# A change to a kernel

A Trainium2 kernel in raw Bass. Each change is traced through the code before it is run; then its result is given, and at the end why.

## The inputs

From the reference program:

~~~python
D_MODEL = 1024
BATCH = 1
SEQ = 1024
DEPTH = 1
CHUNK = 64
CONV_DIM = 512
CONV_WIDTH = 31
SB_HEADS = 8
SB_HEAD_DIM = 64
SB_DIM = SB_HEADS * SB_HEAD_DIM
Q_BLOCK = 128
N_BRANCH = 2
PEER_HEADS = 8
PEER_KEY_DIM = 256
PEER_HALF = PEER_KEY_DIM // 2
N_KEYS = 128
N_EXPERTS = N_KEYS * N_KEYS
PEER_TOPK = 16
TOKEN_BLOCK = 128
LN_EPS = 1e-5
DEEPNORM_ALPHA = (2.0 * DEPTH) ** 0.25
DEEPNORM_BETA = (8.0 * DEPTH) ** -0.25
COL_CONV = 0
COL_Q = COL_CONV + 2 * CONV_DIM
COL_K = COL_Q + SB_DIM
COL_V = COL_K + SB_DIM
COL_GATE = COL_V + SB_DIM
IN_COLS = COL_GATE + N_BRANCH * D_MODEL
kernel_name = "hybrid_conv_stickbreak_peer_deepnorm"
_drawn_inputs = setup_inputs
def setup_inputs(seed: int = 0) -> dict:
    key = jax.random.key(seed)
    ks = jax.random.split(key, 24)
    L, D = DEPTH, D_MODEL
    f32 = jnp.float32
    nrm = lambda k, shape, s: jax.random.normal(k, shape, f32) * s
    x = jax.random.normal(ks[0], (BATCH, SEQ, D), f32)
    w_in = nrm(ks[1], (L, D, IN_COLS), D ** -0.5)
    col_scale = jnp.ones((IN_COLS,), f32).at[COL_V:COL_GATE].set(DEEPNORM_BETA)
    w_in = w_in * col_scale
    b_in = nrm(ks[2], (L, IN_COLS), 0.02)
    conv_w_dw = nrm(ks[3], (L, CONV_WIDTH, CONV_DIM), CONV_WIDTH ** -0.5)
    conv_b_dw = nrm(ks[4], (L, CONV_DIM), 0.02)
    conv_ln_g = 1.0 + nrm(ks[5], (L, CONV_DIM), 0.02)
    conv_ln_b = nrm(ks[6], (L, CONV_DIM), 0.02)
    conv_w_pw2 = nrm(ks[7], (L, CONV_DIM, D), DEEPNORM_BETA * CONV_DIM ** -0.5)
    conv_b_pw2 = nrm(ks[8], (L, D), 0.02)
    sb_w_o = nrm(ks[9], (L, SB_DIM, D), DEEPNORM_BETA * SB_DIM ** -0.5)
    w_out = nrm(ks[10], (L, D, D), DEEPNORM_BETA * D ** -0.5)
    b_out = nrm(ks[11], (L, D), 0.02)
    ln1_g = 1.0 + nrm(ks[12], (L, D), 0.02)
    ln1_b = nrm(ks[13], (L, D), 0.02)
    peer_w_q = nrm(ks[14], (L, D, PEER_HEADS * PEER_KEY_DIM), D ** -0.5)
    peer_keys_1 = nrm(ks[15], (L, PEER_HEADS, N_KEYS, PEER_HALF), PEER_HALF ** -0.5)
    peer_keys_2 = nrm(ks[16], (L, PEER_HEADS, N_KEYS, PEER_HALF), PEER_HALF ** -0.5)
    peer_u = nrm(ks[17], (L, N_EXPERTS, D), D ** -0.5)
    peer_v = nrm(ks[18], (L, N_EXPERTS, D), DEEPNORM_BETA)
    ln2_g = 1.0 + nrm(ks[19], (L, D), 0.02)
    ln2_b = nrm(ks[20], (L, D), 0.02)
    return {"x": x, "w_in": w_in, "b_in": b_in,
            "conv_w_dw": conv_w_dw, "conv_b_dw": conv_b_dw,
            "conv_ln_g": conv_ln_g, "conv_ln_b": conv_ln_b,
            "conv_w_pw2": conv_w_pw2, "conv_b_pw2": conv_b_pw2,
            "sb_w_o": sb_w_o, "w_out": w_out, "b_out": b_out,
            "ln1_g": ln1_g, "ln1_b": ln1_b,
            "peer_w_q": peer_w_q, "peer_keys_1": peer_keys_1, "peer_keys_2": peer_keys_2,
            "peer_u": peer_u, "peer_v": peer_v,
            "ln2_g": ln2_g, "ln2_b": ln2_b}
def setup_inputs(seed=0):
    import zlib
    import numpy as np
    out = dict(_drawn_inputs(seed))
    spreads = {}
    factors = {'b_in': 3.204,
     'conv_b_dw': 3.484,
     'conv_ln_g': 4.199,
     'conv_ln_b': 4.323,
     'conv_b_pw2': 2.834,
     'ln2_g': 2.836,
     'ln2_b': 2.949}
    for name, (base, spread) in spreads.items():
        noise = np.random.default_rng([zlib.crc32(name.encode()), seed]).standard_normal(out[name].shape)
        drawn = base * np.exp(spread * noise) if base else spread * noise
        out[name] = __import__('jax').numpy.asarray(drawn.astype(out[name].dtype))
    for name, factor in factors.items():
        out[name] = (out[name] * factor).astype(out[name].dtype)
    return out
~~~

## The kernel

This version passes the check below. Parts that the changes do not touch are left out, as marked.

~~~python
import math
from contextlib import ExitStack
import concourse.bass as bass
from concourse import mybir
F32 = mybir.dt.float32
F32R = mybir.dt.float32r
BF16 = mybir.dt.bfloat16
U32 = mybir.dt.uint32
ALU = mybir.AluOpType
ACT = mybir.ActivationFunctionType
AX_X = mybir.AxisListType.X
P = 128
D = 1024
S = 1024
KD = D // P
NB = S // P
HALF = 512
# ... lines 18 to 20 left out
PAD = TAPS - 1
HEADS = 8
DH = 64
PAIRS = HEADS // 2
PH = 8
NKEY = 128
# ... lines 27 to 32 left out
BLK = 4
QUAD = 32
# ... lines 35 to 56 left out
UNITS = [(p, b) for p in range(PAIRS) for b in range(BLK, NB)]
NU = len(UNITS)
GROUP = 4
TURNS = NB * PH
# ... lines 61 to 70 left out
def width(n):
    return (NB - UNITS[n][1]) * P
# ... lines 73 to 105 left out
def build(nc, xT_d, x_d, w_proj_d, w_v_d, w_mix_d, w_out_d, slabs_d, uv_d, cols_d, bv_d,
          b_out_d, ln1_g_d, ln1_b_d, ln2_g_d, ln2_b_d, out_d):
    ctx = ExitStack()
    with ctx:
# ... lines 110 to 193 left out
        kq_late = at(24, 2, NB, P)
# ... lines 195 to 203 left out
        ln2_b_bc = at(188, D)
        pre2 = at(192, D)
        onehot = at(196, TOPK, 2 * TOPK)
        onehot_row = at(196, HALF)
        cand = at(198, TOPK, TOPK)
        diag = at(199, DIAGS, QUAD)
# ... lines 210 to 214 left out
        two_eyes = at(203.5, 2 * P)
        ident = two_eyes[:, 0:P]
        quad_eye = at(204.5, QUAD)
# ... lines 218 to 241 left out
        ps = ctx.enter_context(nc.psum_tensor("ps", [P, 8, HALF], F32))
# ... lines 243 to 320 left out
        odd_copied = sem("odd_copied")
        merged = sem("merged")
# ... lines 323 to 326 left out
        out_ready = sem("out_ready")
# ... lines 328 to 330 left out
        stored = sem("stored")
# ... lines 332 to 366 left out
        def row_of(pb):
            return ((pb + BLK) % NB) * P
        @block.sync
        def _(sp_eng):
# ... lines 371 to 387 left out
            def load_conv(c, j):
# ... lines 389 to 392 left out
                src = w_proj_d[2 * c + j, :, :].rearrange("p (a b) -> p a b", b=HALF)
                sp_eng.dma_start(kT[:, 2 * j:2 * j + 2, 0:HALF], src).then_inc(wconv_in[j], 16)
# ... lines 395 to 416 left out
            sp_eng.dma_start(x_in[0], x_d[row_of(0):row_of(0) + P, :]).then_inc(x_loaded, 16)
# ... lines 418 to 425 left out
            def load_x(pb):
                sp_eng.wait_ge(x1_ready, pb)
                sp_eng.dma_start(x_in[pb // BLK], x_d[row_of(pb):row_of(pb) + P, :]).then_inc(x_loaded, 16)
            def store_out(pb):
                sp_eng.wait_ge(out_ready, pb + 1)
                sp_eng.dma_start(out_d[row_of(pb):row_of(pb) + P, :], pre2).then_inc(stored, 16)
            def load_w_late(m):
                if m >= 2:
                    sp_eng.wait_ge(branch_late, m - 1)
                sp_eng.dma_start(w_mix_late[m % 2], w_mix_d[m, :, :]).then_inc(wgate_in[m % 2], 16)
            def load_part(i):
                if i >= 4:
                    sp_eng.wait_ge(part_done, i - 3)
                if i < 2 * PAIRS:
                    src = w_proj_d[(3 * CC + i) if i < PAIRS else (2 * CC + i - PAIRS), :, :]
                else:
                    k = 2 * (i - 2 * PAIRS)
                    src = w_v_d[:, k:k + 2, :]
                sp_eng.dma_start(w_part[i % 4], src).then_inc(w_part_in[i % 4], 16)
            def load_xT_late(p):
                sp_eng.wait_ge(z_late, 2 * BLK * (p + 1))
                sp_eng.dma_start(xT_late[:, 2 * p:2 * p + 2, :], xT_d[:, 2 * p:2 * p + 2, 1, :]).then_inc(xT_in[p], 16)
            def load_wout_late(q):
                sp_eng.dma_start(w_out_late[q], w_out_d[:, 2 * q:2 * q + 2, :]).then_inc(w_part_in[q], 16)
            load_slab(0)
            load_x(1)
            load_slab(1)
            load_slab(2)
            load_x(2)
            load_x(3)
            load_slab(3)
            sp_eng.wait_ge(wout_done, BLK)
            sp_eng.dma_start(ln2_g_bc, ln2_g_d.partition_broadcast(P)).then_inc(rows2_in, 16)
            sp_eng.dma_start(ln2_b_bc, ln2_b_d.partition_broadcast(P)).then_inc(rows2_in, 16)
            for i in range(4, LATE_SLAB):
                if i - 4 < 2 * (CC - 1):
                    load_conv((i - 2) // 2, 1 - i % 2)
                load_slab(i)
            sp_eng.wait_ge(y_read, 1)
            load_part(0)
            sp_eng.wait_ge(score_psum, LATE_SLAB)
            for i in range(1, 4):
                load_part(i)
            sp_eng.wait_ge(conv_late_done, CC)
            sp_eng.dma_start(bv_bc, bv_d.partition_broadcast(P)).then_inc(bv_late_in, 16)
            store_out(0)
            for i in range(4, PARTS):
                load_part(i)
            load_xT_late(0)
            store_out(1)
            for p in range(1, PAIRS):
                load_xT_late(p)
            last_unit = PAIRS * BLK - 1
            sp_eng.wait_ge(att_late_done, 2 * last_unit + 2)
            sp_eng.wait_ge(turned_late, 4 * last_unit + 2)
            load_w_late(0)
            sp_eng.wait_ge(turned_late, 4 * last_unit + 4)
            sp_eng.wait_ge(y_read, 2)
            load_w_late(1)
            sp_eng.wait_ge(values_late, 2 * last_unit + 2)
            load_wout_late(0)
            load_w_late(2)
            sp_eng.wait_ge(idx_ready, START + 3 * PH)
            sp_eng.dma_start(x_in[1], x_d[row_of(BLK):row_of(BLK) + P, :]).then_inc(x_loaded, 16)
            sp_eng.dma_start(b_out_bc[1], b_out_d.partition_broadcast(P)).then_inc(rows_late_in, 16)
            sp_eng.dma_start(ln1_g_bc[1], ln1_g_d.partition_broadcast(P)).then_inc(rows_late_in, 16)
            sp_eng.dma_start(ln1_b_bc[1], ln1_b_d.partition_broadcast(P)).then_inc(rows_late_in, 16)
            load_w_late(3)
            load_w_late(4)
            store_out(2)
            load_w_late(5)
            load_w_late(6)
            load_w_late(7)
            sp_eng.wait_ge(branch_late, KD - 1)
            load_wout_late(1)
            sp_eng.wait_ge(gate_late_psum, 2 * KD)
            load_wout_late(2)
            load_wout_late(3)
            load_x(BLK + 1)
            load_x(BLK + 2)
            sp_eng.wait_ge(wout_done, BLK + 3)
            load_slab(LATE_SLAB)
            load_x(BLK + 3)
            load_slab(LATE_SLAB + 1)
            load_slab(LATE_SLAB + 2)
# ... lines 511 to 519 stand in the diff
                pool.sem_inc(s, START)
            for j in range(CC):
                pool.memset(conv_in[:, j, HALF:HALF + PAD], 0.0).then_inc(pad_ready, 1)
            pool.memset(mean_w[1], 1.0 / CONV).then_inc(consts, 1)
            pool.memset(zeros[:, :], 0.0).then_inc(consts, 1)
            pool.memset(two_eyes, 0.0).then_inc(pool_step, 1)
            pool.memset(quad_eye, 0.0).then_inc(pool_step, 1)
            pool.iota(iota_i[:, :], pattern=[[1, TOPK]], base=0, channel_multiplier=0).then_inc(consts, 1)
            def ones_where(tile, n, base):
                return pool.affine_select(out=tile, in_=tile, compare_op=ALU.not_equal, fill=1.0, base=base,
                                          pattern=[[-1, n]], channel_multiplier=1)
            pool.wait_ge(pool_step, 2)
            for r in range(P // QUAD):
                last = ones_where(quad_eye, QUAD, -r * QUAD)
                if r < 3:
                    last.then_inc(pool_step, 1)
                    pool.wait_ge(pool_step, 3 + r)
            last.then_inc(consts, 1)
            ones_where(two_eyes[:, 0:P], P, 0).then_inc(consts, 1)
            ones_where(two_eyes[:, P:2 * P], P, 0).then_inc(consts, 1)
            pool.wait_ge(v_read, BLK)
            pool.memset(starts[:, P:HALF], 0.0).then_inc(starts_ready, 1)
            pool.tensor_copy(starts[:, 0:P], ident).then_inc(starts_ready, 1)
            for k in range(2):
                pool.memset(stick[:, k, 0:1], 0.0).then_inc(stick_zero, 1)
            with pool.Fori(0, TURNS) as t:
                wait_alone(pool, idx_ready, START + t + 1, consts)
                for s in range(TOPK):
                    if s % RING == 0:
                        pool.tensor_copy(idx_now[:, s:s + RING],
                                         idx_f[:, s:s + RING]).then_inc(idx_copied, 1)
                        wait_alone(pool, idx_copied, START + t * 2 + (s // RING + 1), consts)
                    wait_alone(pool, expert_used[s % RING], START + t * 2 + s // RING, consts)
                    pool.indirect_dma_start(
                        out=ring[:, s % RING, :], out_offset=None, in_=uv_d,
                        in_offset=bass.IndirectOffsetOnAxis(ap=idx_now[:, s:s + 1], axis=0),
                    ).then_inc(gathered[s % RING], 16)
        @block.tensor
        def _(pe):
            pe.wait_ge(consts, 6)
            with pe.Fori(0, 4) as it:
                for j in range(4):
                    pe.wait_ge(w1_split, it * 4 + j + 1)
                    pe.wait_ge(psum_read[j], START + it)
                    for k in range(KD):
                        if j == 0:
                            pe.wait_ge(x_split, k + 1)
                        last = split_products(ps[:, 2 * j + 1, :], (w1_hi_r[:, j, k, :], w1_lo_r[:, j, k, :]),
                                              (x_hi_r[:, k, :], x_lo_r[:, k, :]), k == 0, k == KD - 1)
                    last.then_inc(proj_done, 1)
            def value_block(b):
                j = b % 4
                if j % 2 == 1:
                    pe.wait_ge(psum_read[j // 2], START + CC)
                for k in range(KD):
                    if b == BLK:
                        pe.wait_ge(wv_split, k + 1)
                    ts = slice(j * P, (j + 1) * P)
                    last = split_products(ps[:, j, :], (x_hi_r[:, k, ts], x_lo_r[:, k, ts]),
                                          (wv_hi_r[:, k, :], wv_lo_r[:, k, :]), k == 0, k == KD - 1)
                last.then_inc(v_done, 1)
            def conv_mean(h, bank):
                for c in range(CC):
                    last = nc.tensor.matmul(ps[:, bank, :], mean_w[h], conv_h[h][:, c, :], start=(c == 0), stop=(c == CC - 1))
                last.then_inc(mean_done, 1)
            def conv_var(h, bank):
                for c in range(CC):
                    pe.wait_ge(squared, CC * (1 - h) + c + 1)
                    last = nc.tensor.matmul(ps[:, bank, :], mean_w[h], conv_sq[h][:, c, :], start=(c == 0), stop=(c == CC - 1))
                last.then_inc(var_done, 1)
            for b in range(BLK, NB):
                value_block(b)
            pe.wait_ge(psum_read[2], START + CC)
            pe.wait_ge(psum_read[3], START + CC)
            def scores_of(n):
                p, b = UNITS[n]
                w = width(n)
                if n == 0:
                    pe.wait_ge(v_read, 2)
                else:
                    pe.wait_ge(beta_done, 2 * n)
                for hd in range(2):
                    r = slice(hd * DH, (hd + 1) * DH)
                    last = nc.tensor.matmul(ps[:, hd, 0:w], q_early[r, p, (b - BLK) * P:(b - BLK + 1) * P],
                                            kT[r, p, b * P:S], start=True, stop=True, skip_group_check=True)
# ... lines 605 to 617 left out
            def values_of(n):
# ... lines 619 to 626 left out
                for m in range(NB - b):
                    for hd in range(2):
                        r = slice(hd * DH, (hd + 1) * DH)
                        last = nc.tensor.matmul(ps[r, 4 + p % 2, (b - BLK) * P:(b - BLK + 1) * P],
                                                v_block(b + m)[:, p * P + hd * DH:p * P + (hd + 1) * DH],
                                                att_kq[:, 2 * (n % 2) + hd, m * P:(m + 1) * P],
                                                start=(m == 0), stop=(b + m == NB - 1), skip_group_check=True)
                last.then_inc(av_done, 1)
            def gate_group(n):
# ... lines 636 to 639 left out
                for k in range(KD):
                    ws = slice(g * D + k * P, g * D + (k + 1) * P)
# ... lines 642 to 662 left out
            for m in range(KD):
# ... lines 664 to 666 left out
                for y, src in ((0, conv_h[1]), (1, q_early)):
                    for k in range(CC):
                        o = y * HALF + k * P
                        last = nc.tensor.matmul(ps[:, 2 * (m % 3) + y, :], w_branch[:, m % 4, o:o + P],
                                                src[:, k, :], start=(k == 0), stop=(k == CC - 1))
# ... lines 672 to 686 left out
                        last = nc.tensor.matmul(ps[:, bank + h, :], mixT[c][:, j, k, :],
                                                w[:, h * HALF:(h + 1) * HALF],
                                                start=(k == 0), stop=(k == KD - 1))
                if k1 == KD:
                    last.then_inc(wout_done, 1)
            def transposes(pb):
                c, j = pb // BLK, pb % BLK
                bank = (4, 4, 6, 4)[j] if c == 0 else 4 + 2 * (j % 2)
                pe.wait_ge(x1_ready, BLK if pb == 2 else pb + 1)
                if pb == 3:
                    pe.wait_ge(x1T_ready, 2)
                for k in range(KD):
                    last = nc.tensor.transpose(ps_flat[:, bank * HALF + k * P:bank * HALF + (k + 1) * P],
                                               x1[c][:, j, k * P:(k + 1) * P], ident)
                last.then_inc(x1T_psum, 1)
            def queries_block(i):
                c, _ = SLABS[i]
                pe.wait_ge(slab_in, 16 * (i + 1))
                pe.wait_ge(x1T_ready, 1 if c == 0 else BLK + 3)
                if c == 1:
                    pe.wait_ge(score_ready, i)
                w = slab[c][:, 0:KD * 2 * P].rearrange("p (a b) -> p a b", b=2 * P)
                for half in range(2):
                    for k in range(KD):
                        last = nc.tensor.matmul(ps[:, 4, half * P:(half + 1) * P], w[:, k, half * P:(half + 1) * P],
                                                x1T[:, 0, k, :], start=(k == 0), stop=(k == KD - 1))
                last.then_inc(q_psum, 2)
            def queries_chunk(i, half, k0, k1):
                c, _ = SLABS[i]
                j0, j1 = slab_blocks(i)
                if k0 == 0:
                    pe.wait_ge(slab_in, 16 * (i + 1))
                    pe.wait_ge(x1T_ready, BLK * (c + 1))
                    pe.wait_ge(score_ready, i)
                w = slab[c][:, 0:KD * 2 * P].rearrange("p (a b) -> p a b", b=2 * P)
                for k in range(k0, k1):
                    last = nc.tensor.matmul(ps[:, 4 + half, j0 * P:j1 * P], w[:, k, half * P:(half + 1) * P],
                                            x1T[:, j0:j1, k, :], start=(k == 0), stop=(k == KD - 1))
                if k1 == KD:
                    last.then_inc(q_psum, 1)
            def scores(i):
                c, _ = SLABS[i]
                j0, j1 = slab_blocks(i)
                pe.wait_ge(q_ready, 2 * i + 2)
                if i >= 1:
                    pe.wait_ge(score_ready, i)
                if ALONE <= i < LATE_SLAB:
                    pe.wait_ge(glu_late_done, (i - ALONE) // 2 + 1)
                keys = slab[c][:, KD * 2 * P:KD * 2 * P + 2 * NKEY]
                for j in range(j0, j1):
                    for half in range(2):
                        if slab_alone(i):
                            q, out = qT_block[:, half, :], ps[:, 5, half * P:(half + 1) * P]
                        else:
                            o = (j % 2) * 2 * P + half * P
                            q, out = qT_chunk[c][:, half, j * P:(j + 1) * P], ps[:, 6 + j // 2, o:o + P]
                        last = nc.tensor.matmul(out, q, keys[:, half * P:(half + 1) * P], start=True, stop=True,
                                                skip_group_check=True)
                last.then_inc(score_psum, 1)
            def experts(t, g):
                pe.wait_ge(diag_ready, t * TOPK + 2 * g + 2)
                for turn in range(4):
                    s, h = 2 * g + turn // 2, turn % 2
                    cs = slice(D + h * HALF, D + (h + 1) * HALF)
                    for r in range(P // QUAD):
                        out = (r + turn) % 4 * QUAD
                        rows = slice(r * QUAD, (r + 1) * QUAD)
                        last = nc.tensor.matmul(ps[out:out + QUAD, y_bank(t // PH) + turn, :], diag[rows, s % DIAGS, :],
                                                ring[rows, s % RING, cs], start=False, stop=False, skip_group_check=True)
                    if h == 1:
                        last.then_inc(expert_used[s % RING], 1)
            def clear_y(pb):
                if pb <= BLK and pb >= 1:
                    pe.wait_ge(y_read, pb)
                if pb == BLK + 1:
                    pe.wait_ge(score_ready, len(SLABS))
                if pb > BLK + 1:
                    pe.wait_ge(y_read, pb - 1)
                for bank in range(4):
                    nc.tensor.matmul(ps[:, y_bank(pb) + bank, :], zeros[:, 0:P], zeros[:, :], start=True, stop=True,
# ... lines 767 to 777 stand in the diff
                    pe.wait_ge(w_part_in[i % 4], (i // 4 + 1) * 16)
                    if i == 0:
                        pe.wait_ge(xT_part_in, 16)
                        pe.wait_ge(score_ready, LATE_SLAB)
                    if i >= 2:
                        pe.wait_ge(part_read, i - 1)
                w = w_part[i % 4].rearrange("p (a b) -> p a b", b=P)
                for k in range(k0, k1):
                    last = nc.tensor.matmul(ps[:, 4 + i % 2, :], w[:, k, :], xT_part[:, k, :],
                                            start=(k == 0), stop=(k == KD - 1))
                if k1 == KD:
                    last.then_inc(part_done, 1)
            def part_values(k):
                i = 2 * PAIRS + k // 2
                if k % 2 == 0:
                    pe.wait_ge(w_part_in[i % 4], (i // 4 + 1) * 16)
                w = w_part[i % 4].rearrange("p (a b) -> p a b", b=HALF)
                for b in (2, 3, 0, 1):
                    if k == 0 and b == 2:
                        pe.wait_ge(std_done, 2)
                    if k == 0 and b == 0:
                        pe.wait_ge(part_read, 2 * PAIRS)
                    last = nc.tensor.matmul(ps[:, 4 + b, :], xT_part[:, k, b * P:(b + 1) * P], w[:, k % 2, :],
                                            start=(k == 0), stop=(k == KD - 1))
                if k % 2 == 1:
                    last.then_inc(part_done, 1)
            def late_conv_mean():
                pe.wait_ge(conv_late_done, CC)
                pe.wait_ge(consts, 7)
                pe.wait_ge(score_ready, LATE_SLAB)
                conv_mean(0, 6)
            def late_products(c, i):
                k, g = i % KD, i < KD
                if i == 0:
                    pe.wait_ge(score_ready, ALONE + 2 * c)
                if i == 0 and c == 0:
                    pe.wait_ge(xT_part_in, 16)
                    pe.wait_ge(x1T_ready, BLK)
                if k == 0:
                    pe.wait_ge(wconv_in[int(g)], 16 * (c + 1))
                last = nc.tensor.matmul(ps[:, 6 + int(g), :], w_conv[int(g)][k // CC][:, k % CC, :], xT_part[:, k, :],
                                        start=(k == 0), stop=(k == KD - 1))
                if k == KD - 1:
                    last.then_inc(conv_g_psum if g else conv_a_psum, 1)
            def stick_scores(u, hd):
                p, b = late_unit(u)
                w = (NB - b) * P
                if u == 0 and hd == 0:
                    pe.wait_ge(part_read, 2 * PAIRS)
                    pe.wait_ge(values_read, BLK)
                else:
                    pe.wait_ge(tanh_done, 2 * u + hd)
                r = slice(hd * DH, (hd + 1) * DH)
                for c0 in range(0, w, HALF):
                    c1 = min(c0 + HALF, w)
                    last = nc.tensor.matmul(ps[:, 4 + c0 // HALF, 0:c1 - c0], q_late[r, p, b * P:(b + 1) * P],
                                            kT[r, p, b * P + c0:b * P + c1], start=True, stop=True, skip_group_check=True)
                last.then_inc(z_late, 1)
            def stick_turns(u, hd, g):
                _, b = late_unit(u)
                i = 2 * u + hd
                pe.wait_ge(att_late_done, i + 1)
                if 2 * i + g >= 1:
                    pe.wait_ge(kq_late_done, 2 * i + g)
                for m in range(4 * g, min(4 * g + 4, NB - b)):
                    last = nc.tensor.transpose(ps[:, 6, (m % 4) * P:(m % 4 + 1) * P],
                                               tanh_late[hd][:, m * P:(m + 1) * P], ident)
                last.then_inc(turned_late, 1)
            def stick_values(u, hd):
                p, b = late_unit(u)
                i = 2 * u + hd
                pe.wait_ge(kq_late_done, 2 * i + 2)
                if b == 0 and hd == 0 and p >= 1:
                    pe.wait_ge(heads_out, p)
                r = slice(hd * DH, (hd + 1) * DH)
                for m in range(NB - b):
                    last = nc.tensor.matmul(ps[r, 7, b * P:(b + 1) * P],
                                            v_block(b + m)[:, p * P + hd * DH:p * P + (hd + 1) * DH],
                                            kq_late[:, hd, m, :], start=(m == 0), stop=(b + m == NB - 1),
                                            skip_group_check=True)
# ... lines 858 to 977 left out
            merge(NB - 1)
        @block.scalar
        def _(act):
# ... lines 981 to 1101 left out
            def q_chunk_out(i, half):
                c, _ = SLABS[i]
                j0, j1 = slab_blocks(i)
                act.wait_ge(q_psum, 2 * i + half + 1)
                nc.scalar.activation(qT_chunk[c][:, half, j0 * P:j1 * P], ps[:, 4 + half, j0 * P:j1 * P],
                                     ACT.Copy).then_inc(q_ready, 1)
            def score_out(i):
# ... lines 1109 to 1111 left out
                if c == 1 and j1 > 1:
                    act.wait_ge(x1_ready, NB)
                if j0 == 0:
                    r = c * BLK * PH + h
                    act.wait_ge(idx_ready, START + r)
                    src = ps[:, 5 if slab_alone(i) else 6, 0:2 * NKEY]
                    last = nc.scalar.activation(live, src, ACT.Copy)
# ... lines 1119 to 1126 left out
            def expert_weights(t, g, steps):
# ... lines 1128 to 1134 left out
                for s in (s0, s0 + 1):
                    f = s - DIAGS
                    act.wait_ge(expert_used[f % RING], START + t * 2 + (f // RING + 1 if f >= 0 else 0))
                    nc.scalar.activation(diag[:, s % DIAGS, :], quad_eye, ACT.Copy,
                                         scale=wcol[:, s:s + 1]).then_inc(diag_ready, 1)
            def odd_out(pb):
                for s in (RING - 1, RING - 3):
                    act.wait_ge(expert_used[s], START + (pb + 1) * 2 * PH)
                if pb >= 1:
                    act.wait_ge(stored, pb * 16)
                act.wait_ge(idx_ready, START + min((pb + 1) * PH + 1, TURNS))
                y = y_bank(pb)
                nc.scalar.activation(pre2.rearrange("p (a b) -> p a b", b=HALF), ps[:, y + 1:y + 4:2, :],
                                     ACT.Copy).then_inc(odd_copied, 1)
                nc.scalar.activation(onehot_row, ps[:, y + 2, :], ACT.Copy).then_inc(odd_copied, 1)
# ... lines 1150 to 1170 left out
            def stick_tanh(u, hd):
                _, b = late_unit(u)
                w = (NB - b) * P
# ... lines 1174 to 1186 left out
            def stick_kq(u, hd, g):
                _, b = late_unit(u)
                i = 2 * u + hd
                n = min(4, NB - b - 4 * g) * P
# ... lines 1191 to 1297 left out
            odd_out(NB - 1)
            finish_std(NB - 1)
        @block.vector
        def _(dve):
# ... lines 1302 to 1319 left out
            def conv_tap(steps, c, k):
                tap = c * TAPS + C_CW + k
                src = conv_in[:, c, PAD - k:PAD - k + HALF]
                out = conv_h[1][:, c, :]
                if k == 0:
                    ins = nc.vector.tensor_scalar(out, src, cols[:, tap:tap + 1], cols[:, C_CB + c:C_CB + c + 1],
                                                  ALU.mult, ALU.add)
                else:
                    ins = nc.vector.scalar_tensor_tensor(out=out, in0=src, scalar=cols[:, tap:tap + 1], in1=out,
                                                         op0=ALU.mult, op1=ALU.add)
# ... lines 1330 to 1333 left out
            def glu(c):
# ... lines 1335 to 1337 left out
                nc.vector.scalar_tensor_tensor(out=conv_in[:, c, 0:HALF], in0=ps[:, a0 + 1, :],
                                               scalar=cols[:, C_A + c:C_A + c + 1], in1=glu_gate[:, c, :], op0=ALU.add,
# ... lines 1340 to 1346 left out
            def value_out(b):
# ... lines 1348 to 1350 left out
                nc.vector.tensor_tensor(v_early[:, b - BLK, :], ps[:, b % 4, :], bv_early, ALU.add).then_inc(v_read, 1)
            def split_gates(m):
                for g in range(2):
                    gs = slice(g * D, (g + 1) * D)
# ... lines 1355 to 1394 left out
            value_out(NB - 1)
            def break_stick(n, hd):
                w = width(n)
                dve.wait_ge(rest_done, 2 * n + hd + 1)
                nc.vector.tensor_tensor_scan(stick[:, hd, 1:w], rest[:, hd, 0:w - 1], starts[:, 0:w - 1], 0.0,
                                             ALU.mult, ALU.add).then_inc(stick_done, 1)
# ... lines 1401 to 1421 left out
            def mix(m):
# ... lines 1423 to 1427 left out
                nc.vector.scalar_tensor_tensor(out=gate_a, in0=ps[:, bank, :].rearrange("p (b t) -> p b t", t=P),
                                               scalar=cols[:, m + C_PW:m + C_PW + 1], in1=gate_a, op0=ALU.add, op1=ALU.mult)
# ... lines 1430 to 1432 left out
                nc.vector.tensor_tensor(gate_a, gate_a, gate_b, ALU.add).then_inc(mixed, 1)
# ... lines 1434 to 1439 left out
                nc.vector.bn_aggr(mv[:, :], stats[:, :, :].rearrange("p a b -> p (a b)")).then_inc(var_ready, 1)
            def norm_scale(tile, steps, std_ready, turn):
                dve.wait_ge(std_ready, turn + 1)
                steps.link(nc.vector.reciprocal(rstd[:, :], std[:, :]))
                steps.link(nc.vector.tensor_scalar(tile, tile, mv[:, 0:1], rstd[:, 0:1], ALU.subtract, ALU.mult))
            def x1_pre(pb):
                c, j = pb // BLK, pb % BLK
                bank = 6 if c == 0 else 4 + 2 * (j % 2)
                steps = Steps(dve, ln1_step, pb * 5)
                dve.wait_ge(wout_done, pb + 1)
                dve.wait_ge(x_loaded, (pb + 1) * 16)
                nc.vector.scalar_tensor_tensor(out=x_in[c], in0=x_in[c], scalar=ALPHA,
                                               in1=ps_flat[:, bank * HALF:(bank + 2) * HALF],
                                               op0=ALU.mult, op1=ALU.add).then_inc(pre_read, 1)
                dve.wait_ge(pre_read, pb + 1)
                steps.link(nc.vector.tensor_tensor(x_in[c], x_in[c], b_out_bc[c], ALU.add))
                norm_stats(x_in[c], steps, var1_ready)
                assert steps.n == 2
            def x1_norm(pb):
                c, j = pb // BLK, pb % BLK
                steps = Steps(dve, ln1_step, pb * 5 + 2)
                norm_scale(x_in[c], steps, std1_ready, pb)
                steps.link(nc.vector.tensor_tensor(x_in[c], x_in[c], ln1_g_bc[c], ALU.mult))
                nc.vector.tensor_tensor(x1[c][:, j, :], x_in[c], ln1_b_bc[c], ALU.add).then_inc(x1_ready, 1)
                assert steps.n == 3
            def x1_block(pb):
                x1_pre(pb)
                x1_norm(pb)
            dve.wait_ge(consts, 6)
            nc.vector.tensor_copy(iota16[:, :], iota_i[:, :]).then_inc(iota_ready, 1)
            dve.wait_ge(iota_ready, 1)
            def score_of(r):
                b, h = r // PH % BLK, head_of(r)
                return live if b == 0 else store[:, b - 1, h, :]
            def topk_half(steps, r, half, k):
                s_half = score_of(r)[:, half * NKEY:(half + 1) * NKEY]
                top = top_v[:, half, 8 * k:8 * k + 8]
                steps.link(nc.vector.max(top, s_half))
                steps.link(nc.vector.max_index(top_i[:, half, 8 * k:8 * k + 8], top, s_half))
                if k == 0:
                    steps.link(nc.vector.match_replace(s_half, top, s_half, NEG))
            def topk_pairs(steps, r, k):
                cf = cand.rearrange("p a b -> p (a b)")
                top = top_s[:, 8 * k:8 * k + 8]
                if k == 0:
                    steps.link(nc.vector.tensor_tensor(cand, top_v[:, 0, :].unsqueeze(2).to_broadcast([P, TOPK, TOPK]),
                                                       top_v[:, 1, :].unsqueeze(1).to_broadcast([P, TOPK, TOPK]), ALU.add))
                steps.link(nc.vector.max(top, cf))
                steps.link(nc.vector.max_index(pos[:, 8 * k:8 * k + 8], top, cf))
                if k == 0:
                    steps.link(nc.vector.match_replace(cf, top, cf, NEG))
                if k == 1:
                    nc.vector.tensor_scalar(soft, top_s[:, :], top_s[:, 0:1], None, ALU.subtract).then_inc(shifted, 1)
            def expert_index(steps, r, k):
                oh = onehot.rearrange("p k (a j) -> p k a j", a=2)
                if k == 0:
                    nc.vector.tensor_scalar(top_i[:, 0, :], top_i[:, 0, :], 7, None, ALU.logical_shift_left)
                    nc.vector.tensor_scalar(pos_ab[:, :, 0], pos[:, :], 4, None, ALU.logical_shift_right)
                    steps.link(nc.vector.tensor_scalar(pos_ab[:, :, 1], pos[:, :], 15, None, ALU.bitwise_and))
                    steps.link(nc.vector.tensor_tensor(
                        oh, pos_ab[:, :, :].unsqueeze(3).to_broadcast([P, TOPK, 2, TOPK]),
                        iota16[:, :].unsqueeze(1).unsqueeze(1).to_broadcast([P, TOPK, 2, TOPK]), ALU.is_equal))
                if k == 1:
                    steps.link(nc.vector.tensor_tensor(
                        oh, oh, top_i[:, :, :].unsqueeze(1).to_broadcast([P, TOPK, 2, TOPK]), ALU.mult))
                    dve.wait_ge(idx_copied, START + r * 2)
                    nc.vector.tensor_reduce(idx_f, onehot, AX_X, ALU.add).then_inc(idx_ready, 1)
            def softmax(r):
                dve.wait_ge(exp_ready, r + 1)
                nc.vector.reciprocal(rden[:, :], den[:, :]).then_inc(soft_step, 1)
                dve.wait_ge(soft_step, r + 1)
                nc.vector.tensor_scalar(gates[:, r % (BLK * PH), :], soft, rden[:, 0:1], None,
                                        ALU.mult).then_inc(gates_ready, 1)
            def dots(t, g):
                c, j = t // (BLK * PH), t // PH % BLK
                for s in range(2 * g, 2 * g + 2):
                    dve.wait_ge(gathered[s % RING], (t * 2 + (s // RING + 1)) * 16)
                    last = nc.vector.scalar_tensor_tensor(
                        out=ring[:, s % RING, 0:D], in0=x1[c][:, j, :], scalar=1.0, in1=ring[:, s % RING, 0:D],
                        op0=ALU.mult, op1=ALU.mult, accum_out=hcol[:, s:s + 1])
# ... lines 1520 to 1526 stand in the diff
                if part == 0:
                    dve.wait_ge(y_read, pb + 1)
                    norm_stats(pre2, Steps(dve, ln2_step, pb * 4), var2_ready)
                if part == 1:
# ... lines 1531 to 1538 stand in the diff
                dve.wait_ge(conv_a_psum, c + 1)
                if c == 0:
                    nc.vector.memset(mean_w[0], 1.0 / CONV).then_inc(consts, 1)
                dve.wait_ge(glu_gate_ready, c + 1)
                nc.vector.scalar_tensor_tensor(out=conv_in_late[:, 0:HALF], in0=ps[:, 6, :], scalar=cols[:, C_A + c:C_A + c + 1],
                                               in1=glu_late, op0=ALU.add, op1=ALU.mult).then_inc(glu_late_done, 1)
                nc.vector.tensor_copy(conv_in_late[:, HALF:HALF + PAD], pads[c]).then_inc(tap_late_step, 1)
                dve.wait_ge(tap_late_step, c * TAPS + 1)
            def late_tap(i):
                c, k = divmod(i, TAPS)
                tap = C_CW + c * TAPS + k
                src, out = conv_in_late[:, PAD - k:PAD - k + HALF], conv_h[0][:, c, :]
                if k == 0:
                    ins = nc.vector.tensor_scalar(out, src, cols[:, tap:tap + 1], cols[:, C_CB + c:C_CB + c + 1],
                                                  ALU.mult, ALU.add)
                else:
                    ins = nc.vector.scalar_tensor_tensor(out=out, in0=src, scalar=cols[:, tap:tap + 1], in1=out,
                                                         op0=ALU.mult, op1=ALU.add)
                if k == TAPS - 1:
                    ins.then_inc(conv_late_done, 1)
                else:
                    ins.then_inc(tap_late_step, 1)
                    dve.wait_ge(tap_late_step, c * TAPS + k + 2)
            def values_out(b):
                if b == 0:
                    dve.wait_ge(part_done, PARTS)
                    dve.wait_ge(bv_late_in, 16)
                nc.vector.tensor_tensor(v_late[:, b, :], ps[:, 4 + b, :], bv_bc, ALU.add).then_inc(values_read, 1)
            def late_starts():
                nc.vector.memset(starts_late[:, P:S], 0.0)
                nc.vector.memset(stick_late[:, 0:1], 0.0)
                nc.vector.tensor_copy(starts_late[:, 0:P], ident).then_inc(starts_late_step, 1)
                dve.wait_ge(starts_late_step, 1)
            def late_stick(u, hd):
                _, b = late_unit(u)
                w = (NB - b) * P
                i = 2 * u + hd
                dve.wait_ge(rest_late_done, i + 1)
                if i >= 1:
                    dve.wait_ge(att_late_done, i)
                nc.vector.tensor_tensor_scan(stick_late[:, 1:w], rest_late[:, hd, 0:w - 1], starts_late[:, 0:w - 1], 0.0,
                                             ALU.mult, ALU.add).then_inc(stick_late_done, 1)
                dve.wait_ge(stick_late_done, i + 1)
                nc.vector.scalar_tensor_tensor(out=tanh_late[hd][:, 0:w], in0=tanh_late[hd][:, 0:w], scalar=1.0,
                                               in1=stick_late[:, 0:w], op0=ALU.add, op1=ALU.mult).then_inc(att_late_done, 1)
            def late_mixed(m):
                dve.wait_ge(gate_late_ready, 2 * m + 2)
                dve.wait_ge(branch_late, m + 1)
                nc.vector.scalar_tensor_tensor(out=gate_late[:, 0, :], in0=ps[:, 6, :], scalar=cols[:, m + C_PW:m + C_PW + 1],
                                               in1=gate_late[:, 0, :], op0=ALU.add, op1=ALU.mult)
                nc.vector.tensor_tensor(gate_late[:, 1, :], ps[:, 7, :], gate_late[:, 1, :],
                                        ALU.mult).then_inc(mix_late_step, 1)
                dve.wait_ge(mix_late_step, m + 1)
                nc.vector.tensor_tensor(mixT[1][:, :, m, :], gate_late[:, 0, :].rearrange("p (b t) -> p b t", t=P),
                                        gate_late[:, 1, :].rearrange("p (b t) -> p b t", t=P),
                                        ALU.add).then_inc(mixed_late, 1)
            def beside(t, g):
                G = t * STEPS + g
                c, odd = divmod(t - 1, 2)
                if 0 <= c < CC and odd == 0 and g == 6:
                    late_glu(c)
                c, o = divmod(G - PH - STEPS + 1, 2 * STEPS)
                if 0 <= c < CC and 0 <= o < 2 * STEPS - 1:
                    for i in range(o * TAPS // 15, (o + 1) * TAPS // 15):
                        late_tap(c * TAPS + i)
                if t == 10 and 1 <= g < 1 + CC:
                    if g == 1:
                        dve.wait_ge(mean_done, 2)
                    conv_centre_one(0, 6, g - 1)
                if t == 11 and g == 0:
                    conv_rstd(0)
                if t == 11 and 1 <= g < 1 + CC:
                    conv_scale_one(0, g - 1)
                if G == PART0 + 24:
                    for b in range(BLK):
                        values_out(b)
                if G == ATT0:
                    late_starts()
                for u in range(PAIRS * BLK):
                    for hd in range(2):
# ... lines 1619 to 1631 left out
            def pick(r, part, steps):
                k = part % 2
                if part == 0:
                    dve.wait_ge(score_ready, slab_of(r) + 1)
                if part < 4:
                    topk_half(steps, r, part // 2, k)
                elif part < 6:
# ... lines 1639 to 1644 left out
            for part in range(8):
                pick(0, part, steps)
# ... lines 1647 to 1674 left out
            y_out(NB - 1)
            for part in range(4):
                finish(NB - 1, part)
# ... lines 1678 to 1726 left out
~~~

## The check

Each version is built for the chip and then run in the instruction-level simulator with its race detector on. The run must end, and the outputs must be finite and agree with the reference within bounds. A version can fail by a data race, a semaphore race, a deadlock, NaN or inf, wrong values, a read of memory that it has not written, or a refusal by the build. The simulator fills memory that was never written with NaN and refuses most reads of bytes that still belong to an earlier tile.

## Change 1, to the kernel above

~~~diff
--- before.py
+++ after.py
@@ -511,9 +511,13 @@
             store_out(3)
             for i in range(LATE_SLAB + 3, len(SLABS)):
                 load_slab(i)
-            for pb in range(BLK, NB):
+            for pb in range(BLK, NB - 1):
                 store_out(pb)
-            sp_eng.wait_ge(stored, 16 * NB)
+            for half in range(2):
+                hs = slice(half * HALF, (half + 1) * HALF)
+                sp_eng.wait_ge(out_ready, NB + half)
+                sp_eng.dma_start(out_d[row_of(NB - 1):row_of(NB - 1) + P, hs], pre2[:, hs]).then_inc(stored, 16)
+            sp_eng.wait_ge(stored, 16 * (NB + 1))
         @block.gpsimd
         def _(pool):
             for s in psum_read + expert_used + [idx_ready, idx_copied]:
@@ -767,11 +771,17 @@
                                      skip_group_check=True)
             def merge(pb):
                 y = y_bank(pb)
-                pe.wait_ge(odd_copied, 2 * pb + 2)
-                for turn, part, start in ((1, pre2[:, 0:HALF], True), (3, pre2[:, HALF:2 * HALF], False),
-                                          (2, onehot_row, False)):
-                    last = nc.tensor.matmul(ps[:, y + turn % 2, :], two_eyes[:, turn * QUAD:turn * QUAD + P], part,
-                                            start=start, stop=False, skip_group_check=True)
+                for turn, part in ((1, pre2[:, 0:HALF]), (2, onehot_row), (3, pre2[:, HALF:2 * HALF])):
+                    pe.wait_ge(odd_copied, 2 * pb + (1 if turn == 1 else 2))
+                    if turn == 3:
+                        pe.wait_ge(merged, 2 * pb + 1)
+                    for r in range(P // QUAD):
+                        src = (r + turn) % 4 * QUAD
+                        rows, out = slice(src, src + QUAD), slice(r * QUAD, (r + 1) * QUAD)
+                        last = nc.tensor.matmul(ps[out, y + turn % 2, :], quad_eye[rows, :], part[rows, :],
+                                                start=(turn == 1), stop=False, skip_group_check=True)
+                    if turn == 1:
+                        last.then_inc(merged, 1)
                 last.then_inc(merged, 1)
             def part_columns(i, k0, k1):
                 if k0 == 0:
@@ -1520,7 +1530,7 @@
                 last.then_inc(dots_done, 1)
             def y_out(pb):
                 c, j = pb // BLK, pb % BLK
-                dve.wait_ge(merged, pb + 1)
+                dve.wait_ge(merged, 2 * pb + 2)
                 nc.vector.scalar_tensor_tensor(out=pre2, in0=x1[c][:, j, :], scalar=ALPHA, in1=ps_flat[:, y_bank(pb) * HALF:(y_bank(pb) + 2) * HALF],
                                                op0=ALU.mult, op1=ALU.add).then_inc(y_read, 1)
             def finish(pb, part):
@@ -1531,8 +1541,12 @@
                     norm_scale(pre2, Steps(dve, ln2_step, pb * 4 + 1), std2_ready, pb)
                 if part == 2:
                     Steps(dve, ln2_step, pb * 4 + 3).link(nc.vector.tensor_tensor(pre2, pre2, ln2_g_bc, ALU.mult))
-                if part == 3:
+                if part == 3 and pb + 1 < NB:
                     nc.vector.tensor_tensor(pre2, pre2, ln2_b_bc, ALU.add).then_inc(out_ready, 1)
+                if part == 3 and pb + 1 == NB:
+                    for half in range(2):
+                        hs = slice(half * HALF, (half + 1) * HALF)
+                        nc.vector.tensor_tensor(pre2[:, hs], pre2[:, hs], ln2_b_bc[:, hs], ALU.add).then_inc(out_ready, 1)
             def late_glu(c):
                 if c >= 1:
                     dve.wait_ge(conv_late_done, c)
~~~

### Trace

1. The diff, in order.
 - Sync: `store_out` now runs for pb 4..6. Block 7 goes out as two half-row DMAs after `out_ready` 8 and 9. The final `stored` wait is 16*9.
 - PE `merge`: three 128x128 matmuls with `two_eyes` become twelve 32x32-tile matmuls with `quad_eye`, in turn order 1, 2, 3. `odd_copied` waits are 2pb+1 and 2pb+2. `merged` now counts two per block. Banks are y and y+1.
 - DVE `y_out` waits for `merged` 2pb+2.
 - DVE `finish` part 3: for pb 7 the final addition is done in halves, each incrementing `out_ready`.

2. Does the tail store count correctly? `out_ready` gets 1 per block for pb 0..6, so 7, then 8 and 9 from the halves. Half 0 waits for `NB + half` = 8, half 1 for 9. `store_out(6)` waits for 7. `stored` gets 7*16 = 112, plus 32 = 144, and `16 * (NB + 1)` = 144. The two halves may be in flight on one semaphore, but only the full 144 is awaited, so an intermediate value decides nothing.

3. Can a half store disturb another waiter on `stored`? The printed one is `act.wait_ge(stored, pb * 16)` in `odd_out`, at most 112 for pb = 7. The half DMAs issue only after `out_ready` 8, which follows `odd_copied`, `merged` and `y_read` of block 7. They cannot contribute to 112.

4. Bytes: DMA half 0 reads `pre2[:, 0:512]` while DVE writes `pre2[:, 512:1024]`. These are disjoint. Both halves read the product by `ln2_g_bc`; that instruction goes through `Steps(...).link`, the same chain the full-width add used, and both halves follow it. Each half adds matching slices of `ln2_b_bc`, and each lands in columns `hs` of the same 128 output rows. The store covers all 1024 columns.

5. Is the merge arithmetic the same? The old stationary `two_eyes[:, turn*32 : turn*32+128]` has its 1 for output m at partition (m + 32*turn) mod 128. New: output quadrant r takes rows `(r + turn) % 4 * QUAD`. For turn 1: r=0 from 32, r=1 from 64, r=2 from 96, r=3 from 0. For turn 3: r=0 from 96, r=1 from 0. Turn 2: r=0 from 64, r=3 from 32. All agree with the old rotation.

6. Is `quad_eye[rows, :]` an identity in every quadrant? The four `ones_where(quad_eye, QUAD, -r * QUAD)` fill 1 where p - j - 32r = 0, so p = 32r + j. Each 32-row band is an identity. Its last fill increments `consts` within the six that `pe.wait_ge(consts, 6)` awaits: mean_w, zeros, iota, quad_eye and the two eyes. It sits at 204.5 KiB after `two_eyes` (203.5 plus 1 KiB), and ACT reads it throughout for `diag`, so it must stay intact.

7. Operands: lhsT 32x32 and rhs `part[rows, :]` 32x512 start on the same partition. The output is 32 partitions by 512 fp32, one bank. Row and column starts are 0/32/64/96. `experts` already issues matmuls of this form.

8. Flags. Turn 1 has `start=True` on each of four quadrants of bank y+1. The Trainium skill's PSUM page says a first matmul clears the bits of the bank over only the quadrants it writes, so r=1 does not clear r=0's bits. Turn 3 then adds on all four quadrants. Turn 2 adds into bank y, where `clear_y` and the experts set the bits. Result: y = own + rotated y+2, and y+1 = rotated y+1 + rotated y+3, as before.

9. Bank conflicts between row tiles. The same page reports a collision when two row tiles write one bank x quadrant at once. Inside a turn the four outputs are four different quadrants. Turn 1 writes y+1 quadrant 0 from row tile 32; turn 3 writes it from row tile 96. Between them stands `pe.wait_ge(merged, 2 * pb + 1)`, fed by turn 1's r=3 matmul. Is r=3 enough for r=0..2? The TensorE page states that matmuls complete in program order, so it is. Turn 2 goes to bank y, untouched by turns 1 and 3.

10. Experts against merge. Bank y quadrant r was written by row tile r (turn 0), and merge turn 2 uses another row tile. Bank y+1 quadrant r was written by row tile r-1, and merge turn 1 uses r+1. Both merge turns follow `odd_copied`, which follows ACT's wait on `expert_used[RING - 1]` at START + (pb+1)*16. With two increments per turn and 8 turns, that is the last s=15, h=1 matmul of the block. Completion order covers all earlier ones.

11. Is the earlier wait of turn 1 too early? `odd_copied` 2pb+1 comes from the single activation that reads banks y+1 and y+3 and writes both halves of `pre2`. For pb=0 that is 1, for pb=4 it is 9, for pb=7 it is 15. Earlier blocks gave two each, in ACT's strict FIFO order. The remaining ACT copy reads bank y+2, while PE writes y+1: different banks. Turn 2 reads `onehot_row` and waits for 2pb+2; turn 3 comes after that wait too and reads `pre2` written by the first copy.

12. `merged` values: pb=0 gives 1, 2; pb=4 gives 9, 10; pb=7 gives 15, 16. PE waits for 1, 9, 15 and DVE for 2, 10, 16. The PE self-wait is behind issued matmuls that need nothing further, so no cycle. When DVE passes 2pb+2, turn 3 and, in order, turn 2 are finished. Overwriting `pre2` and reading banks y, y+1 is safe, and later DVE writes to `onehot` stand behind that wait.

13. Neighbours: `clear_y` writes the full array to a bank set. For pb 1..4 it waits for `y_read` pb, after the previous merge was read. For pb 6 and 7 it waits for `y_read` 5 and 6. For pb 5 the wait is `score_ready`; `y_bank` is not printed, and neither is any further waiter on `merged`.

14. Forecast from the printed lines: no fault is found. The riskiest new access is turn 3 writing bank y+1 from a different row tile than turn 1, closed by `pe.wait_ge(merged, 2 * pb + 1)`. The version should pass.

Verdict before the run: it passes the check (chance of passing: 88 in 100).

### Result

The version passed the check. It also gave the right result on a Trainium2 chip.

## Why change 1 passed

A near version failed with a data race:

~~~text
PsumBankConflict: PSUM bank conflict (core 0): PE WRITE(ps) and the earlier PE WRITE(ps) both use PSUM bank 1, partitions 0-31, and nothing orders them: the earlier instruction is PE instruction #2535 and engine PE is only synchronized with PE instructions through #2534. PSUM collision: two Tensor Engine matmuls from different row tiles (stationary operands at SBUF partitions 32 and 96, tiling mode 32x32) write the same PSUM bank quadrant (partitions 0-31 and 0-31) without ordering. The PE array runs different row tiles of one tiling mode concurrently; on trn2 this is NRT error 1004 (PSUM_COLLISION) at 4 or more fp32 columns per matmul and silently wrong sums at 1-2 columns.
[cut]
~~~

From that version to this one:

~~~diff
--- before.py
+++ after.py
@@ -772,15 +772,15 @@
             def merge(pb):
                 y = y_bank(pb)
-                for turn, part, start in ((1, pre2[:, 0:HALF], True), (3, pre2[:, HALF:2 * HALF], False),
-                                          (2, onehot_row, False)):
-                    if turn == 1:
-                        pe.wait_ge(odd_copied, 2 * pb + 1)
-                    if turn == 2:
-                        pe.wait_ge(odd_copied, 2 * pb + 2)
+                for turn, part in ((1, pre2[:, 0:HALF]), (2, onehot_row), (3, pre2[:, HALF:2 * HALF])):
+                    pe.wait_ge(odd_copied, 2 * pb + (1 if turn == 1 else 2))
+                    if turn == 3:
+                        pe.wait_ge(merged, 2 * pb + 1)
                     for r in range(P // QUAD):
                         src = (r + turn) % 4 * QUAD
                         rows, out = slice(src, src + QUAD), slice(r * QUAD, (r + 1) * QUAD)
-                        last = nc.tensor.matmul(ps[out, y + turn % 2, :], quad_eye[rows, :], part[rows, :], start=start,
-                                                stop=False, skip_group_check=True)
+                        last = nc.tensor.matmul(ps[out, y + turn % 2, :], quad_eye[rows, :], part[rows, :],
+                                                start=(turn == 1), stop=False, skip_group_check=True)
+                    if turn == 1:
+                        last.then_inc(merged, 1)
                 last.then_inc(merged, 1)
             def part_columns(i, k0, k1):
@@ -1531,5 +1531,5 @@
             def y_out(pb):
                 c, j = pb // BLK, pb % BLK
-                dve.wait_ge(merged, pb + 1)
+                dve.wait_ge(merged, 2 * pb + 2)
                 nc.vector.scalar_tensor_tensor(out=pre2, in0=x1[c][:, j, :], scalar=ALPHA, in1=ps_flat[:, y_bank(pb) * HALF:(y_bank(pb) + 2) * HALF],
                                                op0=ALU.mult, op1=ALU.add).then_inc(y_read, 1)
~~~

The easy place to break is `merge`. It replaces matmuls over all 128 rows, whose single row tile protected the same bank sequence, with 32x32 tiles. Turns 1 and 3 both write bank `y + 1`. For `r = 0`, `src` is 32 at turn 1 and 96 at turn 3, yet both write partitions 0-31. The PSUM page and the message give the rule: different row tiles of one tiling mode may not write one bank quadrant unordered, and queue order is not enough.

`pe.wait_ge(merged, 2 * pb + 1)` keeps it right. Turn 1's last matmul increments `merged`, and the TensorE page says matmuls complete in program order, so that one increment covers all four. `y_out` accordingly waits for `2 * pb + 2`.

The near version ran turn 3 directly after turn 1 with no increment or wait between. Its message names bank 1, partitions 0-31, stationary operands at 32 and 96, and an earlier write #2535 with PE synchronized only through #2534. That fits turn 1 and turn 3 at `r = 0`; likely block 0, since the message names no source line. Moving turn 2 between them puts its work in bank `y`, but the wait is what orders the pair.

Inside a turn the four outputs lie in four different quadrants. The experts' earlier writes are ordered through ACT's waits on `expert_used` before `odd_copied`.

The trace in hindsight. The forecast was right. Step 9 decided it: it found the turn 1 and turn 3 pair on bank `y + 1`, row tiles 32 and 96, and the wait that closes it. The near version's message names the same pair of partitions. Steps 10 and 12 closed the experts against the merge and the doubled `merged` counts (1, 2; 9, 10; 15, 16), which recount correctly. Step 13 left `y_bank`, and any unprinted waiter on `merged`, open; the pass shows no fault there in the simulator, and the separate chip run gave the right result.

To carry over. When a full-height TensorE matmul is split into 32x32 tiles, list the row tile of each write per PSUM bank and quadrant, and look for a completion wait or an explicit drain between any two writes from different row tiles of one tiling mode.
